# A change to a kernel

A Trainium2 kernel in Tile. Each change is traced through the code before it is run; then its result is given, and at the end why.

## The inputs

From the reference program:

~~~python
D_MODEL = 1024
BATCH = 1
SEQ = 1024
DEPTH = 1
HEAD_DIM = 64
BLOCK = 128
A_Q_HEADS = 16
A_KV_HEADS = 2
A_GROUP = A_Q_HEADS // A_KV_HEADS
A_WINDOW = 128
B_PATTERNS = ((128, 1), (512, 4), (2048, 16))
B_HEADS_PER_GROUP = 8
B_HEADS = B_HEADS_PER_GROUP * len(B_PATTERNS)
A_Q_W = A_Q_HEADS * HEAD_DIM
A_KV_W = A_KV_HEADS * HEAD_DIM
B_W = B_HEADS * HEAD_DIM
B_OUT_W = B_HEADS_PER_GROUP * HEAD_DIM
IN_W = A_Q_W + 2 * A_KV_W + 3 * B_W + 2 * D_MODEL
D_FF = -(-8 * D_MODEL // (3 * 256)) * 256
ROPE_THETA = 10000.0
LN_EPS = 1e-5
DEEPNORM_ALPHA = (2 * DEPTH) ** 0.25
DEEPNORM_BETA = (8 * DEPTH) ** -0.25
NEG_INF = -1e30
kernel_name = "hybrid_swa_sink_dilated_gated_deepnorm_adaln"
_drawn_inputs = setup_inputs
def setup_inputs(seed: int = 0) -> dict:
    key = jax.random.key(seed)
    ks = jax.random.split(key, 20)
    f32 = jnp.float32
    nrm = lambda k, shape, scale: jax.random.normal(k, shape, f32) * scale
    x = jax.random.normal(ks[0], (BATCH, SEQ, D_MODEL), f32)
    c = jax.random.normal(ks[1], (BATCH, D_MODEL), f32)
    offset = jax.random.randint(ks[2], (BATCH, 1), 0, 1024, dtype=jnp.int32)
    positions = offset + jnp.arange(SEQ, dtype=jnp.int32)[None, :]
    return {
        "x": x,
        "c": c,
        "positions": positions,
        "w_ada": nrm(ks[3], (DEPTH, D_MODEL, 6 * D_MODEL), 0.1 * D_MODEL ** -0.5),
        "b_ada": nrm(ks[4], (DEPTH, 6 * D_MODEL), 0.01),
        "w_in": nrm(ks[5], (DEPTH, D_MODEL, IN_W), D_MODEL ** -0.5),
        "sinks": nrm(ks[6], (DEPTH, A_Q_HEADS), 1.0),
        "w_branch_a": nrm(ks[7], (DEPTH, A_Q_W, D_MODEL), A_Q_W ** -0.5),
        "w_branch_b": nrm(ks[8], (DEPTH, B_OUT_W, D_MODEL), B_OUT_W ** -0.5),
        "w_o": nrm(ks[9], (DEPTH, D_MODEL, D_MODEL), DEEPNORM_BETA * D_MODEL ** -0.5),
        "ln1_g": 1.0 + nrm(ks[10], (DEPTH, D_MODEL), 0.02),
        "ln1_b": nrm(ks[11], (DEPTH, D_MODEL), 0.02),
        "w_gate_up": nrm(ks[12], (DEPTH, D_MODEL, 2 * D_FF), D_MODEL ** -0.5),
        "w_down": nrm(ks[13], (DEPTH, D_FF, D_MODEL), DEEPNORM_BETA * D_FF ** -0.5),
        "ln2_g": 1.0 + nrm(ks[14], (DEPTH, D_MODEL), 0.02),
        "ln2_b": nrm(ks[15], (DEPTH, D_MODEL), 0.02),
    }
def setup_inputs(seed=0):
    import zlib
    import numpy as np
    out = dict(_drawn_inputs(seed))
    spreads = {}
    factors = {'b_ada': 7.675,
     'sinks': 8.0,
     'ln1_g': 2.804,
     'ln1_b': 2.72,
     'ln2_g': 2.873,
     'ln2_b': 2.865}
    for name, (base, spread) in spreads.items():
        noise = np.random.default_rng([zlib.crc32(name.encode()), seed]).standard_normal(out[name].shape)
        drawn = base * np.exp(spread * noise) if base else spread * noise
        out[name] = __import__('jax').numpy.asarray(drawn.astype(out[name].dtype))
    for name, factor in factors.items():
        out[name] = (out[name] * factor).astype(out[name].dtype)
    return out
~~~

## The kernel

This version passes the check below. Parts that the changes do not touch are left out, as marked.

~~~python
import math
from contextlib import ExitStack
import numpy as np
import concourse.bass as bass
import concourse.tile as tile
from concourse import mybir
from concourse._compat import with_exitstack
F32 = mybir.dt.float32
F32R = mybir.dt.float32r
I32 = mybir.dt.int32
AF = mybir.ActivationFunctionType
OP = mybir.AluOpType
PSUM = bass.MemoryType.PSUM
DRAM = bass.MemoryType.DRAM
P = 128
T = 1024
D = 1024
KC = D // P
HD = 64
NB = T // P
TH = T // 2
A_PAIRS = 8
B_PAIRS = 4
B_DIL = (1, 4, 16)
D_FF = 2816
NF = D_FF // P
ALPHA = 2.0 ** 0.25
EPS = 1e-5
NEG = -1e30
QS = HD ** -0.5
TWO_PI = (6.28125, 0.0019350051879882812, 3.0199159819567866e-07)
PI_F = 3.1415925
ROUND = 12582912.0
SWAP16 = [(i + 16) % 32 for i in range(32)]
class Weights:
    def __init__(self, nc, pool, raw_bufs=3):
        self.nc, self.pool, self.ahead = nc, pool, raw_bufs
        self.jobs, self.raws, self.done, self.sent, self.used = [], {}, [], 0, 0
        self.limit, self.scaled = None, set()
    def add(self, src, kh, scale=None, dest=None):
        self.jobs.append((src, kh, scale, dest))
    def send(self):
        while self.sent < min(len(self.jobs) if self.limit is None else self.limit, len(self.done) + self.ahead):
            raw = self.pool.tile([P, 512], F32, name="w_raw", tag="w_raw", bufs=self.ahead)
            self.nc.sync.dma_start(raw, self.jobs[self.sent][0])
            self.raws[self.sent] = raw
            self.sent += 1
    def scale(self, i):
        scale = self.jobs[i][2]
        if scale is not None and i not in self.scaled:
            self.nc.gpsimd.tensor_tensor(self.raws[i], self.raws[i], scale(), op=OP.mult)
            self.scaled.add(i)
    def step(self):
# ... lines 54 to 60 left out
        if dest is None:
            hi, lo = [self.pool.tile([P, 512], F32R, name=s, tag=s, bufs=4) for s in ("w_hi", "w_lo")]
# ... lines 63 to 68 left out
    def prepare(self, pieces):
        while len(self.done) < min(self.used + pieces, len(self.jobs)):
            self.step()
    def take(self, pieces):
        self.prepare(pieces)
        got = self.done[self.used:self.used + pieces]
        self.used += pieces
        kh = got[0][2]
        n = 512 // kh
        return lambda k: [got[k // kh][s][:, (k % kh) * n:(k % kh + 1) * n] for s in range(2)]
@with_exitstack
def decoder_layer(ctx: ExitStack, tc: tile.TileContext, I, out, dbg=None):
    nc = tc.nc
    dbg = dbg or {}
    const = ctx.enter_context(tc.tile_pool(name="const", bufs=1))
    wpool = ctx.enter_context(tc.tile_pool(name="wpool", bufs=2))
    bigu = ctx.enter_context(tc.tile_pool(name="bigu", bufs=8))
    dram = ctx.enter_context(tc.tile_pool(name="dram", bufs=1, space=DRAM))
    ctx.enter_context(tc.manual_schedule())
    c_raw = const.tile([P, KC], F32, name="c_raw")
    nc.sync.dma_start(c_raw, I["c"])
    b_pp = const.tile([P, 48], F32, name="b_pp")
    ident = const.tile([P, P], F32, name="ident")
    ones = const.tile([P, P], F32, name="ones")
    nc.vector.memset(ones, 1.0)
    def split(hi, lo, src):
        nc.scalar.activation(hi, src, AF.Copy)
        nc.vector.tensor_tensor(lo, src, hi, op=OP.subtract)
    c_act = const.tile([P, KC], F32, name="c_act")
# ... lines 98 to 101 left out
    def wide(name, pool, halves=(0, 1)):
        ts = {(s, t, k): pool.tile([P, 4, TH], F32R, name=f"{name}{s}{t}{k}", tag="big")
              for t in halves for k in range(2) for s in range(2)}
        return lambda s, t, k: ts[s, t, k // 4][:, k % 4]
    u = wide("u", bigu)
    gates = {}
    def mac(ps, w, m, first, last):
        nc.tensor.matmul(ps, w[0], m[0], start=first, stop=False)
        nc.tensor.matmul(ps, w[0], m[1], start=False, stop=False)
        nc.tensor.matmul(ps, w[1], m[0], start=False, stop=last)
    ws = Weights(nc, wpool)
    EARLY = 3
    early_gate_dc, lead_gate_dc = 3, 6
    def add_chunk(src, pieces, kh, scale=None, dest=None):
        for i in range(pieces):
            ws.add(src[:, i * 512:(i + 1) * 512], kh, scale, dest)
# ... lines 118 to 143 left out
    def pair_dest(store, key, pool, name):
        def dest():
            if key not in store:
                store[key] = [pools[pool(key)].tile([P, 2, D], F32R, name=name, tag="big"), 0]
            hl, c = store[key]
            store[key][1] += 1
            return hl[:, 0, c * 512:(c + 1) * 512], hl[:, 1, c * 512:(c + 1) * 512]
        return dest
# ... lines 152 to 164 left out
    tab = ph1.enter_context(tc.tile_pool(name="tab", bufs=1, side="right"))
    ps_pj = ph1.enter_context(tc.tile_pool(name="ps_pj", bufs=2, space=PSUM))
    ps_s = ph1.enter_context(tc.tile_pool(name="ps_s", bufs=2, space=PSUM))
    ps_t = ph1.enter_context(tc.tile_pool(name="ps_t", bufs=2, space=PSUM))
    ps_o = ph1.enter_context(tc.tile_pool(name="ps_o", bufs=2, space=PSUM))
    cos_t = tab.tile([P, T], F32, name="cos_t")
    sin_t = tab.tile([P, T], F32, name="sin_t")
    mask = tab.tile([P, 3, P], F32, name="mask")
    mask_c = tab.tile([P, P], F32, name="mask_c")
    sinks = tab.tile([P, 16], F32, name="sinks")
    nsinks = tab.tile([P, 16], F32, name="nsinks")
    freq = tab.tile([P, 3], F32, name="freq")
    oa_d = dram.tile([A_PAIRS, P, T], F32, name="oa_d")
    ob_d = dram.tile([B_PAIRS, P, T], F32, name="ob_d")
    ga_d = dram.tile([KC, P, T], F32, name="ga_d")
    st_d = dram.tile([B_PAIRS, 3, 2, 2, T], F32, name="st_d")
    wt_d = dram.tile([B_PAIRS, 3, 2, T], F32, name="wt_d")
    wa_d = dram.tile([A_PAIRS, 2, T], F32, name="wa_d")
    h_d = dram.tile([NF, P, T], F32, name="h_d")
    early = {}
    early_src = [*range(EARLY), 46 + early_gate_dc]
    NE = len(early_src)
    with tc.tile_pool(name="pro", bufs=2) as pro:
        wa_t, xt_t, raw_t, early_w, mod_t, low_t = {}, {}, {}, {}, {}, {}
        def fetch(j):
            wa_t[j] = pro.tile([P, 2, D], F32, name="wa", bufs=4)
            xt_t[j] = pro.tile([P, T], F32, name="xt", bufs=4)
            if j == KC - 1:
                nc.sync.dma_start(xt_t[j], I["xT"][j])
            for s in range(2):
                nc.sync.dma_start(wa_t[j][:, s], I["w_ada_m"][j][:, s * D:(s + 1) * D])
            if j < KC - 1:
                nc.sync.dma_start(xt_t[j], I["xT"][j])
            if j == 0:
                nc.sync.dma_start(b_pp, I["b_ada_pp"])
        def fetch_early(e):
            raw_t[e] = pro.tile([P, T], F32, name="e_raw", bufs=NE)
            nc.sync.dma_start(raw_t[e], I["w_in"][early_src[e]])
# ... lines 203 to 209 left out
        diag = pro.tile([P, KC, P], F32, name="diag", bufs=1)
# ... lines 211 to 214 left out
        c_all = pro.tile([P, D], F32, name="c_all", bufs=1)
        pc = [ps_t.tile([P, TH], F32, name="pt") for _ in range(2)]
        def keep_warm(n):
            junk = ps_o.tile([P, TH], F32, name="po")
            for i in range(n):
                nc.tensor.matmul(junk[:, :P], ones, ones, start=i == 0, stop=i == n - 1)
# ... lines 221 to 225 left out
        def ada_sum(j):
            raw = pro.tile([P, 2], F32, name="mod_raw", bufs=2)
            mod_t[j] = mod = pro.tile([P, 2], F32, name="mod", bufs=3)
            for s in range(2):
                nc.vector.tensor_tensor_reduce(out=wa_t[j][:, s], in0=wa_t[j][:, s], in1=c_all, scale=1.0, scalar=0.0,
                                               op0=OP.mult, op1=OP.add, accum_out=raw[:, s:s + 1])
            nc.vector.tensor_tensor(mod, raw, b_pp[:, j:j + 9:8], op=OP.add)
            nc.vector.tensor_scalar(mod[:, 1:2], mod[:, 1:2], 1.0, None, op0=OP.add)
        def modulate(j):
            mod = mod_t.pop(j)
            ut = pro.tile([P, T], F32, name="ut", bufs=2)
            for t in range(2):
                if t == 0 or j in (0, KC - 1):
                    s = slice(t * TH, (t + 1) * TH if j in (0, KC - 1) else T)
                    nc.scalar.activation(ut[:, s], xt_t[j][:, s], AF.Identity, bias=mod[:, 0:1], scale=mod[:, 1:2])
                nc.scalar.activation(u(0, t, j), ut[:, t * TH:(t + 1) * TH], AF.Copy)
            low_t[j] = ut
        def low_parts(j):
            ut = low_t.pop(j)
            for t in range(2):
                nc.vector.tensor_tensor(u(1, t, j), ut[:, t * TH:(t + 1) * TH], u(0, t, j), op=OP.subtract)
        def first_macs(j):
            todo = [(e, k) for e in range(NE) if j >= early_from[e] for k in ([j] if j > early_from[e] else range(j + 1))]
            def mms(e, k, i, part):
                for t in range(2):
                    nc.tensor.matmul(early[e][t], early_w[e][k][i], u(part, t, k), start=(k == 0 and i == part == 0),
                                     stop=(k == KC - 1 and part == 1), skip_group_check=True)
            def high(e, k):
                mms(e, k, 0, 0)
                mms(e, k, 1, 0)
            def low(e, k):
                mms(e, k, 0, 1)
# ... lines 258 to 266 left out
        def table_steps():
# ... lines 268 to 271 left out
            nc.vector.tensor_scalar(turn, ang, 1.0 / (2.0 * math.pi), ROUND, op0=OP.mult, op1=OP.add)
            nc.vector.tensor_scalar(turn, turn, ROUND, None, op0=OP.subtract)
            yield
            nc.vector.scalar_tensor_tensor(ang, turn, -TWO_PI[0], ang, op0=OP.mult, op1=OP.add)
# ... lines 276 to 285 left out
        def early_split(j):
            hi, lo = [pro.tile([P, T], F32R, name=s, bufs=NE) for s in ("e_hi", "e_lo")]
            nc.scalar.activation(hi, raw_t[j], AF.Copy)
            nc.vector.tensor_tensor(lo, raw_t[j], hi, op=OP.subtract)
            early_w[j] = [[x[:, k * P:(k + 1) * P] for x in (hi, lo)] for k in range(KC)]
            pool = (ps_pj, ps_s, ps_o, ps_t)[j]
            early[j] = [pool.tile([P, TH], F32, name=("pj", "s", "po", "pt")[j]) for _ in range(2)]
# ... lines 293 to 324 left out
    att = ph1.enter_context(tc.tile_pool(name="att", bufs=2, side="right", reuse_waits="tile"))
# ... lines 326 to 328 left out
    def soon(n, fn):
        later.append([n, fn])
    def tick():
        for x in later:
            x[0] -= 1
        for x in [x for x in later if x[0] <= 0]:
            later.remove(x)
            x[1]()
    def flush():
        while later:
            tick()
    def gemm_u(ps, w, steps=(1, 5)):
        n = 0
        for t in range(2):
            for k in range(KC):
                mac(ps[t], w(k), (u(0, t, k), u(1, t, k)), k == 0, k == KC - 1)
                if k % 2:
                    if n in steps:
                        ws.step()
                    n += 1
                    yield t if k == KC - 1 else None
    def project(e, evacuate):
        if e in early:
            ps = early.pop(e)
            for t in range(2):
                evacuate(t, ps[t])
            return
        w = ws.take(2)
        ps = [ps_pj.tile([P, TH], F32, name="pj") for _ in range(2)]
        for t in gemm_u(ps, w):
            if t is not None:
                evacuate(t, ps[t])
            yield
    def by_residue(ap, r):
        return ap.rearrange("p (j r) -> p r j", r=r)
    def residue_half(ap, r, t):
        jn = TH // r
        return ap.rearrange("p (r j) -> p r j", r=r)[:, :, t * jn:(t + 1) * jn]
    def rotary(e, r, then):
        res = att.tile([P, T], F32, name="o", bufs=4) if e == 2 else att.tile([P, T], F32, name="r", bufs=1)
        def evacuate(t, ps):
            a = att.tile([P, TH], F32, name="ra", bufs=2)
            b = att.tile([P, TH], F32, name="rb", bufs=2)
            s = slice(t * TH, (t + 1) * TH)
            nc.vector.tensor_tensor(a, ps, cos_t[:, s], op=OP.mult)
            nc.vector.stream_shuffle(b, ps, SWAP16)
            eng = nc.vector if t and e < EARLY else nc.gpsimd
            eng.tensor_tensor(b, b, sin_t[:, s], op=OP.mult)
            eng.tensor_tensor(residue_half(res, r, t), by_residue(a, r), by_residue(b, r), op=OP.add)
            if t:
                then(res)
        return project(e, evacuate)
    LO, HI = slice(0, 64), slice(64, 128)
    def q_stacks(e, r, box):
        def stack(res, h):
            own, other = ((LO, HI), (HI, LO))[h]
            q = att.tile([P, T], F32R, name="qs", bufs=4)
            nc.scalar.activation(q[own], res[own], AF.Copy)
            nc.vector.tensor_tensor(q[other], res[own], q[own], op=OP.subtract)
            box.setdefault("q", []).append(q)
        def then(res):
            for h in range(2):
                soon(2 + h + (4 if e < EARLY else 0), lambda h=h: stack(res, h))
        return rotary(e, r, then)
    def k_stacks(e, r, box):
        def stack(res, h):
            own, other = ((LO, HI), (HI, LO))[h]
            kh = att.tile([P, T], F32R, name="kh", bufs=4)
            kl = att.tile([P, T], F32R, name="kl", bufs=4)
            nc.scalar.activation(kh[own], res[own], AF.Copy)
            nc.sync.dma_start(kh[other].bitcast(F32), kh[own].bitcast(F32))
            nc.vector.tensor_tensor(kl[own], res[own], kh[own], op=OP.subtract)
            nc.sync.dma_start(kl[other].bitcast(F32), kl[own].bitcast(F32))
            box.setdefault("kh", []).append(kh)
            box.setdefault("kl", []).append(kl)
        def then(res):
            for h in range(2):
                soon(2 + h + (2 if e < EARLY else 0), lambda h=h: stack(res, h))
        return rotary(e, r, then)
    def values(e, r, box):
        vt = att.tile([P, T], F32, name="vt", bufs=1)
        box["v"] = v = att.tile([P, NB, P], F32, name="v", bufs=2)
        def turn(h):
            pt = ps_t.tile([P, 4, P], F32, name="pt")
            for i in range(4):
                nc.tensor.transpose(pt[:, i, :], vt[:, (4 * h + i) * P:(4 * h + i + 1) * P], ident)
            nc.vector.tensor_copy(v[:, 4 * h:4 * h + 4, :], pt)
        def evacuate(t, ps):
            nc.scalar.activation(residue_half(vt, r, t), by_residue(ps, r), AF.Copy)
            if t:
                soon(2, lambda: turn(0))
                soon(3, lambda: turn(1))
        return project(e, evacuate)
    def scores(un, qr):
        box, prev, st = un["box"], un["prev"], un["st"]
        probs = att.tile([P, 2, 2, 2, P], F32, name="probs", bufs=2)
        un["probs", qr] = probs
        khs, kls = (box["kh"], box["kl"]) if "kv" not in un else ([kv_a["kh"][un["kv"]]] * 2, [kv_a["kl"][un["kv"]]] * 2)
        pss = [ps_s.tile([P, 2, 2, P], F32, name="s") for _ in range(2)]
        blocks = [(i, 2 * qr + i, 0 if prev(2 * qr + i) else 1) for i in range(2)]
        for i, b, lo in blocks:
            for h in range(2):
                for n, ks in enumerate((khs, kls)):
                    nc.tensor.matmul(pss[h][:, i, lo:], box["q"][h][:, b * P:(b + 1) * P],
                                     ks[h][:, (b - 1 + lo) * P:(b + 1) * P], start=i == 0 and n == 0,
                                     stop=i == 1 and n == 1, skip_group_check=True)
        for h in range(2):
            for i, b, lo in blocks:
# ... lines 437 to 440 left out
    def exponentials(un, qr):
        prev, st, probs = un["prev"], un["st"], un["probs", qr]
        for h in range(2):
            for i in range(2):
                b = 2 * qr + i
                pr = probs[:, h, i, 0 if prev(b) else 1:]
                nc.scalar.activation(pr, pr, AF.Exp, scale=-1.0, bias=st[:, 0, h, b:b + 1], accum_out=st[:, 1, h, b:b + 1])
    def slots_of(un, b0, b1):
        slots = []
        for b in range(b0, b1):
            if un["prev"](b):
                slots.append((b, b - 1))
            slots.append((b, b))
        return slots
    def turn_probs(un, qr):
        probs, half = un.pop(("probs", qr)), qr // 2
        if qr % 2 == 0:
            un["pts", half] = att.tile([P, 2, 8, P], F32, name="ptsb", bufs=2)
# ... lines 459 to 461 left out
        for h in range(2):
            if not (h and together):
                pt = ps_t.tile([P, 4, P], F32, name="pt")
            o = n if h and together else 0
            for i, (b, kb) in enumerate(part):
                nc.tensor.transpose(pt[:, o + i, :], probs[:, h, b - 2 * qr, int(kb == b)], ident)
# ... lines 468 to 471 left out
    def weigh(un, half):
        slots = slots_of(un, 4 * half, 4 * half + 4)
        jobs, i = [], 0
        while i < len(slots):
            b, kb = slots[i]
            n = 2 if i + 1 < len(slots) and slots[i + 1][1] == kb else 1
            jobs.append((kb, i, n, (b - 4 * half) * P))
            i += n
        po = ps_o.tile([P, TH], F32, name="po")
        pts = un.pop(("pts", half))
        if half == 0:
            un["o"] = att.tile([P, T], F32, name="o", bufs=4)
        v = kv_a["v"] if "kv" in un else un["box"]["v"]
        for ji, (kb, i, n, c0) in enumerate(jobs):
            for h in range(2):
                c = un["kv"] if "kv" in un else h
                nc.tensor.matmul(po[(LO, HI)[h], c0:c0 + n * P], v[:, kb, c * 64:(c + 1) * 64], pts[:, h, i:i + n, :],
                                 start=(ji == 0), stop=(ji == len(jobs) - 1), skip_group_check=True)
        nc.scalar.activation(un["o"][:, half * TH:(half + 1) * TH], po, AF.Copy)
    def tok(ap, r):
        return ap.rearrange("p (r j) -> p j r", r=r)
    def nat(ap, r):
        return ap.rearrange("p (j r) -> p j r", r=r)
    def send_stats(un):
        p, g = un["b"]
        pt = ps_t.tile([P, 4, P], F32, name="pt")
        nc.tensor.transpose(pt[:32, 0, :], un["st"].rearrange("p a h b -> p (a h b)"), ident)
        sr = att.tile([32, P], F32, name="sr", bufs=2)
        nc.vector.tensor_copy(sr, pt[:32, 0, :])
        nc.sync.dma_start(st_d[p, g].rearrange("a h (b q) -> (a h b) q", q=P), sr)
    outs, sums = {}, {}
    def keep_sums(un):
        p, st = un["a"], un["st"]
        es = att.tile([P, 2, NB], F32, name="es", bufs=2)
        for h in range(2):
            nc.scalar.activation(es[:, h], st[:, 0, h], AF.Exp, bias=un["sink"](h, sinks))
        nc.vector.tensor_tensor(es, es, st[:, 1], op=OP.add)
        nc.vector.reciprocal(es, es)
        sums["es", p] = es
    def send_sums(p):
        es = sums.pop(("es", p))
        pt = ps_t.tile([P, 4, P], F32, name="pt")
        nc.tensor.transpose(pt[:16, 0, :], es.rearrange("p h b -> p (h b)"), ident)
        sr = att.tile([32, P], F32, name="sr", bufs=2)
        nc.vector.tensor_copy(sr[:16], pt[:16, 0, :])
        side(p)[0].dma_start(wa_d[p].rearrange("h (b q) -> (h b) q", q=P), sr[:16])
    def fetch_bcast(key, src):
        wb = att.tile([P, T], F32, name="wb", bufs=1) if key != A_PAIRS - 1 else att.tile([P, T], F32, name="vt", bufs=1)
        for h in range(2):
            side(key)[0].dma_start(wb[h * 64:(h + 1) * 64], src[h:h + 1].to_broadcast([64, T]))
        sums[key] = wb
    def side(p):
        return (nc.gpsimd, nc.gpsimd) if p == A_PAIRS - 1 else (nc.sync, nc.vector)
    def scale_a(p):
        o = outs.pop(p)
        side(p)[1].tensor_tensor(o, o, sums.pop(p), op=OP.mult)
        side(p)[0].dma_start(oa_d[p], o)
        if "oa" in dbg:
            nc.sync.dma_start(dbg["oa"][p], o)
    def combine_load(p):
        buf = att.tile([P, T], F32, name="cst", bufs=1)
        sums[p] = buf
        st = buf[:16, :6 * P].rearrange("p (g s q) -> p g s q", g=3, s=2)
        for g, r in enumerate(B_DIL):
            for s in range(2):
                for h in range(2):
                    src = st_d[p, g, s, h].rearrange("(r b j) -> b r j", r=r, b=NB)
                    nc.sync.dma_start(st[h * 8:(h + 1) * 8, g, s].rearrange("p (r j) -> p r j", r=r), src)
    def combine_shares(p):
        buf = sums[p]
        st = buf[:16, :6 * P].rearrange("p (g s q) -> p g s q", g=3, s=2)
        nmx = buf[:16, 6 * P:7 * P]
        nc.vector.tensor_tensor(nat(nmx, 4), nat(st[:, 0, 0], 4), tok(st[:, 1, 0], 4), op=OP.min)
        nc.vector.tensor_tensor(nat(nmx, 16), nat(nmx, 16), tok(st[:, 2, 0], 16), op=OP.min)
        for g, r in enumerate(B_DIL):
            nc.vector.tensor_tensor(tok(st[:, g, 0], r), nat(nmx, r), tok(st[:, g, 0], r), op=OP.subtract)
        nc.scalar.activation(st[:, :, 0], st[:, :, 0], AF.Exp)
    def combine_weights(p):
# ... lines 550 to 561 left out
    def combine_apply(p, g):
        og, o0, r = outs[p, g], outs[p, 0], B_DIL[g]
        nc.vector.tensor_tensor(og, og, sums.pop((p, g)), op=OP.mult)
        if g:
            eng = nc.gpsimd if p == B_PAIRS - 1 else nc.vector
            eng.tensor_tensor(nat(o0, r), nat(o0, r), tok(og, r), op=OP.add)
        if g == 2:
            nc.sync.dma_start(ob_d[p], o0)
            if "ob" in dbg:
                nc.sync.dma_start(dbg["ob"][p], o0)
# ... lines 572 to 581 left out
    def sigmoid_half(dst, ps):
        nc.scalar.activation(dst, ps, AF.Tanh, scale=0.5)
        nc.vector.tensor_scalar(dst, dst, 0.5, 0.5, op0=OP.mult, op1=OP.add)
    def act_sigmoid(dst, ps):
        nc.scalar.activation(dst, ps, AF.Tanh, scale=0.5)
        nc.scalar.activation(dst, dst, AF.Copy, bias=0.5, scale=0.5)
    def stream():
        for n, un in enumerate(units):
# ... lines 590 to 600 left out
            if n == 0:
                g = att.tile([P, T], F32, name="wb", bufs=1)
                yield from project(46 + lead_gate_dc, lambda t, ps: act_sigmoid(g[:, t * TH:(t + 1) * TH], ps))
                nc.sync.dma_start(ga_d[lead_gate_dc], g)
        for dc in tail_gates:
            g = att.tile([P, T], F32, name="r", bufs=1)
# ... lines 607 to 612 left out
    def pump(upto):
        while progress[0] < min(upto, total):
            next(flow)
            progress[0] += 1
            tick()
    def unit(n):
        return units[n] if 0 <= n < len(units) else {}
    def tasks(n, i):
        last = unit(n - 1)
        if "b" in last and i == 0:
            send_stats(last)
            if last["b"][1] == 2:
                combine_load(last["b"][0])
        parts = (combine_shares, combine_weights, lambda p: fetch_bcast((p, 0), wt_d[p, 0]))
        if "b" in last and last["b"][1] == 2 and i > (last["b"][0] == B_PAIRS - 1):
            parts[i - 1 - (last["b"][0] == B_PAIRS - 1)](last["b"][0])
        if "a" in last and i == 2:
            send_sums(last["a"])
        if "a" in last and i == 3:
            fetch_bcast(last["a"], wa_d[last["a"]])
        last = unit(n - 2)
        if last.get("b", (0, 0))[1] == 2:
# ... lines 635 to 637 left out
            if (p < B_PAIRS - 1) <= i < 3:
                fetch_bcast((p, i), wt_d[p, i])
        if "a" in last and i == 0:
            scale_a(last["a"])
    LEAD = 6
# ... lines 643 to 645 left out
    g_early = att.tile([P, T], F32, name="cst", bufs=1)
# ... lines 647 to 651 left out
    for s in range(len(subs) + 2):
# ... lines 653 to 655 left out
        at = lambda x: pump(min(int(start + (stop - start) * (i + x) / 4), total - 1))
        if s < len(subs):
            un, qr = subs[s]
            if qr == 0:
                un["st"] = att.tile([P, 2, 2, NB], F32, name="st", bufs=3)
# ... lines 661 to 688 left out
    zp = ctx.enter_context(tc.tile_pool(name="zp", bufs=2, side="right", reuse_waits="tile"))
    misc = ctx.enter_context(tc.tile_pool(name="misc", bufs=1, side="right", reuse_waits="tile"))
    pools["low"] = low = ctx.enter_context(tc.tile_pool(name="low", bufs=6, reuse_waits="tile"))
    ph2b = ExitStack()
    mix = ph2b.enter_context(tc.tile_pool(name="mix", bufs=2, reuse_waits="tile"))
    ps2x = ExitStack()
    ps_2 = ps2x.enter_context(tc.tile_pool(name="ps_2", bufs=8, space=PSUM, reuse_waits="tile"))
    merged = [zp.tile([P, 4, T], F32, name="zt", tag="zt") for _ in range(2)]
    def mrg(dc, t):
        return merged[dc // 4][:, dc % 4, t * TH:(t + 1) * TH]
    o_src = [oa_d[p] for p in range(A_PAIRS)] + [ob_d[p] for p in range(B_PAIRS)]
    o_raws, o_sent = [], [0]
    def send_parts(upto):
        while o_sent[0] < min(upto, len(o_src)) and len(o_raws) < 2:
            raw = mix.tile([P, T], F32, name="o_raw", bufs=2)
            nc.sync.dma_start(raw, o_src[o_sent[0]])
            o_raws.append(raw)
            o_sent[0] += 1
    def o_parts(b):
        parts = []
        for k in range(4):
            send_parts(4 * b + 4)
            hl = low.tile([P, 2, T], F32R, name="o_hl", tag="big")
            split(hl[:, 0], hl[:, 1], o_raws.pop(0))
            parts.append(hl)
        return parts
    shsc = misc.tile([P, 2, KC], F32, name="shsc")
    def ada_steps():
        for m in (2, 3, 4, 5):
            acc = mix.tile([P, T], F32, name="acc", bufs=1)
            raws = {}
            for k in range(KC + 1):
                if k < KC:
                    raws[k] = mix.tile([P, T], F32, name="a_raw", bufs=2)
                    nc.sync.dma_start(raws[k], I["w_ada"][k * P:(k + 1) * P, m * D:(m + 1) * D])
                if k == 1:
                    nc.vector.tensor_scalar(acc, raws[0], c_act[:, 0:1], None, op0=OP.mult)
                elif k > 1:
                    nc.vector.scalar_tensor_tensor(acc, raws[k - 1], c_act[:, k - 1:k], acc, op0=OP.mult, op1=OP.add)
                yield
            yield
            if m in (2, 5):
                gt = (mix if m == 2 else misc).tile([P, T], F32, name=f"gate{m}", bufs=1)
                nc.sync.dma_start(gt, I["b_ada"][:, m * D:(m + 1) * D].to_broadcast([P, D]))
                for t in range(2):
                    s = slice(t * TH, (t + 1) * TH)
                    ps = ps_2.tile([P, TH], F32, name="p2")
# ... lines 736 to 739 left out
            else:
                ps = ps_2.tile([P, TH], F32, name="p2")
# ... lines 742 to 748 left out
    def make_gate(i, *steps, kept=False):
        g = mix.tile([P, T], F32, name="gt", bufs=2)
        gts[i] = g
        if i in (*made_early, bridge) and not kept:
            nc.sync.dma_start(g, ga_d[i - 8])
            return
        ps = [ps_2.tile([P, TH], F32, name="p2") for _ in range(2)]
        for n, t in enumerate(gemm_u(ps, ws.take(2), *steps)):
            if n % 4 == 2 and not kept:
                next(ada, None)
            if t is not None:
# ... lines 760 to 762 left out
    def merge(b, dc, t, ps, g):
        m = mrg(dc, t)
        if b == 0:
            nc.scalar.activation(m, ps, AF.Copy)
        elif b == 1:
            nc.vector.tensor_tensor(m, m, ps, op=OP.add)
            nc.gpsimd.tensor_tensor(m, m, g[:, t * TH:(t + 1) * TH], op=OP.mult)
        else:
            tmp = mix.tile([P, TH], F32, name="gy", tag="half", bufs=4)
            nc.vector.tensor_tensor(tmp, ps, g[:, t * TH:(t + 1) * TH], op=OP.mult)
            nc.gpsimd.tensor_tensor(m, m, tmp, op=OP.add)
    mg = None
    send_parts(2)
    def split_merged(dcs):
        for dc in dcs:
            for t in range(2):
                split(mg(0, t, dc), mg(1, t, dc), mrg(dc, t))
                if "mg" in dbg:
                    nc.sync.dma_start(dbg["mg"][dc * P:(dc + 1) * P, t * TH:(t + 1) * TH], mrg(dc, t))
    for kind, i in order:
# ... lines 783 to 798 left out
        ps = [ps_2.tile([P, TH], F32, name="p2") for _ in range(2)]
# ... lines 800 to 815 left out
    def norm_params(n):
        gb = misc.tile([P, 2, D], F32, name="gb", tag="gb")
        for i, s in enumerate("gb"):
            nc.sync.dma_start(gb[:, i], I[f"ln{n}_{s}"].to_broadcast([P, D]))
        return gb
    bst = {}
    def half_stats(tb, eh):
        if eh == 0:
            bst[tb] = misc.tile([P, 2, 6], F32, name="bst", bufs=3)
        nc.vector.bn_stats(bst[tb][:, eh], zrow(tb)[:, eh * 512:(eh + 1) * 512])
    def moments(tb):
        mv = misc.tile([P, 2], F32, name="bmv", bufs=3)
        nc.vector.bn_aggr(mv, bst.pop(tb))
        rs = misc.tile([P, 2], F32, name="brs", bufs=3)
        nc.vector.tensor_scalar(rs[:, 0:1], mv[:, 1:2], EPS, None, op0=OP.add)
        nc.scalar.activation(rs[:, 0:1], rs[:, 0:1], AF.Sqrt)
        return mv, rs
    def norm_quick(tb, gb, dst=None):
        z = zrow(tb)
        mv, rs = moments(tb)
        nc.vector.scalar_tensor_tensor(z, z, mv[:, 0:1], gb[:, 0], op0=OP.subtract, op1=OP.mult)
        nc.vector.reciprocal(rs[:, 0:1], rs[:, 0:1])
        for c in ((slice(0, D),) if dst is None else (slice(0, 512), slice(512, D))):
            nc.vector.scalar_tensor_tensor(z[:, c], z[:, c], rs[:, 0:1], gb[:, 1, c], op0=OP.mult, op1=OP.add)
            if dst is not None:
                nc.sync.dma_start(dst[tb * P:(tb + 1) * P, c], z[:, c])
    def norm_shared(tb, gb, dst):
        z = zrow(tb)
        mv, rs = moments(tb)
        nc.vector.reciprocal(rs[:, 0:1], rs[:, 0:1])
        nc.vector.scalar_tensor_tensor(rs[:, 1:2], mv[:, 0:1], -1.0, rs[:, 0:1], op0=OP.mult, op1=OP.mult)
        nc.scalar.activation(z, z, AF.Identity, bias=rs[:, 1:2], scale=rs[:, 0:1])
        def finish():
            nc.vector.tensor_tensor(z, z, gb[:, 0], op=OP.mult)
            nc.gpsimd.tensor_tensor(z, z, gb[:, 1], op=OP.add)
            nc.sync.dma_start(dst[tb * P:(tb + 1) * P], z)
        return finish
    zt = [zp.tile([P, 4, T], F32, name="zt", tag="zt") for _ in range(2)]
    def zrow(tb):
        return zt[tb // 4][:, tb % 4, :]
    def m_blk(k, tb):
        c = slice((tb % 4) * P, (tb % 4 + 1) * P)
        return mg(0, tb // 4, k)[:, c], mg(1, tb // 4, k)[:, c]
    xr_t, XB = {}, (4, 6)
    def fetch_x(tb, eh, pool):
        xr_t[tb, eh] = pool.tile([P, 512], F32, name="xr", tag="half" if eh == 0 else "r", bufs=XB[eh])
        nc.sync.dma_start(xr_t[tb, eh], I["x"][tb * P:(tb + 1) * P, eh * 512:(eh + 1) * 512])
    def residual(ps, tb, eh):
        nc.vector.scalar_tensor_tensor(zrow(tb)[:, eh * 512:(eh + 1) * 512], xr_t.pop((tb, eh)), ALPHA, ps,
                                       op0=OP.mult, op1=OP.add)
    banks = [ps_2.tile([P, TH], F32, name="p2") for _ in range(NB)]
    for tb in range(XB[0]):
        fetch_x(tb, 0, mix)
    for kp in range(4):
        w = ws.take(2)
        for k2 in range(2):
            k = 2 * kp + k2
            for tb in range(NB):
                mac(banks[tb], m_blk(k, tb), w(k2), k == 0, k == KC - 1)
                if tb == 1 or (tb == 5 and k >= 2):
                    ws.step()
    for tb in range(NB):
# ... lines 878 to 883 left out
    gx = ctx.enter_context(tc.tile_pool(name="gx", bufs=2, side="right", reuse_waits="tile"))
    x2_ctx = ExitStack()
    x2p = x2_ctx.enter_context(tc.tile_pool(name="x2p", bufs=1, side="right", reuse_waits="tile"))
    ps_f = ctx.enter_context(tc.tile_pool(name="ps_f", bufs=6, space=PSUM, reuse_waits="tile"))
    ps_x = ctx.enter_context(tc.tile_pool(name="ps_x", bufs=2, space=PSUM, reuse_waits="tile"))
    lnpp = misc.tile([P, 2, KC], F32, name="lnpp")
# ... lines 890 to 892 left out
    def normalize(tb):
        z = zrow(tb)
        mv, rs = moments(tb)
        nc.vector.reciprocal(rs[:, 0:1], rs[:, 0:1])
        nc.vector.scalar_tensor_tensor(rs[:, 1:2], mv[:, 0:1], -1.0, rs[:, 0:1], op0=OP.mult, op1=OP.mult)
        nc.scalar.activation(z, z, AF.Identity, bias=rs[:, 1:2], scale=rs[:, 0:1])
    def gain(tb, gb1):
        nc.gpsimd.tensor_tensor(zrow(tb), zrow(tb), gb1[:, 0], op=OP.mult)
        nc.gpsimd.tensor_tensor(zrow(tb), zrow(tb), gb1[:, 1], op=OP.add)
    def turned(dst, t, dc):
        px = ps_x.tile([P, 4, P], F32, name="px")
        for i in range(4):
            nc.tensor.transpose(px[:, i, :], zt[t][:, i, dc * P:(dc + 1) * P], ident)
        nc.scalar.activation(dst, px.rearrange("p a b -> p (a b)"), AF.Identity,
                             bias=lnpp[:, 1, dc:dc + 1], scale=lnpp[:, 0, dc:dc + 1])
    B = {}
    def operand(name, pool):
        B[name] = [pool.tile([P, 4, TH], F32R, name=f"{name}{s}", tag="big") for s in ("h", "l")]
    def split_to(name, k, src, eng=None):
        hi, lo = B[name]
        nc.scalar.activation(hi[:, k], src, AF.Copy)
        (eng or nc.vector).tensor_tensor(lo[:, k], src, hi[:, k], op=OP.subtract)
    raw11 = low.tile([P, 4, TH], F32, name="raw11", tag="big")
    raw21 = x2p.tile([P, 4, TH], F32, name="raw21")
    def early_input(dc):
        name, raw, k = ("b11", raw11, dc) if dc < 4 else ("b21", raw21, dc - 4)
        if name not in B:
            operand(name, bigu)
        turned(raw[:, k], 0, dc)
        split_to(name, k, raw[:, k], nc.gpsimd)
    raws, sums_w, ready = {}, {}, []
    def g_load(p, both=True):
        r1 = gx.tile([P, T], F32, name="r1", bufs=2)
        nc.sync.dma_start(r1, I["w_gate_up"][p])
        r2 = None
        if both:
            r2 = gx.tile([P, T], F32, name="r2", bufs=2)
            nc.sync.dma_start(r2, I["w_gate_up"][NF + p])
        raws[p] = (r1, r2)
    H0, H1 = slice(0, 512), slice(512, 1024)
    def g_sums(p, step):
        r1, r2 = raws[p]
        tt = nc.gpsimd.tensor_tensor
        if step == 0:
            s1 = gx.tile([P, 512], F32, name="s1", bufs=1)
            s2 = gx.tile([P, 512], F32, name="s2", bufs=1)
            sums_w[p] = (s1, s2)
            tt(s1, r2[:, H0], r2[:, H1], op=OP.add)
        elif step == 1:
            tt(sums_w[p][1], sums_w[p][0], r1[:, H0], op=OP.subtract)
        elif step == 2:
            tt(r2[:, H0], r1[:, H0], r2[:, H0], op=OP.subtract)
        else:
            tt(r1[:, H1], r1[:, H1], sums_w[p][1], op=OP.subtract)
    PRODUCTS = ("b11", "b21", "t2", "t1", "t3", "b22", "t4")
    def g_source(p, i):
        r1, r2 = raws[p]
        return (lambda: r1[:, H0], lambda: r1[:, H1], lambda: sums_w[p][1], lambda: sums_w[p][0],
                lambda: r2[:, H0], lambda: r1[:, H1], lambda: r2[:, H1])[i]()
    def g_split(p, i):
        hi, lo = [wpool.tile([P, 512], F32R, name=s, tag=s, bufs=4) for s in ("w_hi", "w_lo")]
        split(hi, lo, g_source(p, i))
        ready.append((hi, lo))
    def product(ps, i, first):
        hi, lo = ready.pop(0)
        b = B[PRODUCTS[i]]
        for k in range(4):
            c = slice(k * P, (k + 1) * P)
            for n, (w, m) in enumerate(((hi, b[0]), (hi, b[1]), (lo, b[0]))):
                nc.tensor.matmul(ps, w[:, c], m[:, k], start=first and k == 0 and n == 0, stop=k == 3 and n == 2,
                                 skip_group_check=True)
    EARLY_PAIRS = 3
    INPUT_AT = {5: (2, 4, 6), 6: (1, 3, 5), 7: (2, 5)}
    input_dc = iter(range(KC))
    fetch_x(0, 1, x2p)
    fetch_x(1, 1, x2p)
    for tb in range(NB):
        half_stats(tb, 0)
        ps = ps_f.tile([P, TH], F32, name="pf")
        for k in range(KC):
            mac(ps, m_blk(k, tb), w_late[k // 2](k % 2), k == 0, k == KC - 1)
            if k in INPUT_AT.get(tb, ()):
                early_input(next(input_dc))
        residual(ps, tb, 1)
# ... lines 977 to 983 left out
        if tb in (4, 5):
            g_split(tb - 4, 0)
            g_split(tb - 4, 1)
        if tb == 5:
            g_load(2, False)
            g_load(0)
        if tb == 6:
            for step in range(3):
                g_sums(0, step)
    acc = {}
    for p in range(EARLY_PAIRS):
        acc[p] = [ps_f.tile([P, TH], F32, name="pf") for _ in range(2)]
    for name, pool in (("t2", bigu), ("t1", bigu), ("t3", low), ("b22", low)):
        operand(name, pool)
    raw_t2 = low.tile([P, 4, TH], F32, name="raw_t2", tag="big")
    spare = misc.tile([P, 4, TH], F32, name="spare", tag="gb")
    late, gated = {}, {}
    def late_input(k):
        r12, r22 = [spare[:, 2 + i] if k == 3 else x2p.tile([P, TH], F32, name="r", tag="r", bufs=6) for i in range(2)]
        turned(r12, 1, k)
        turned(r22, 1, k + 4)
        late[k] = r12, r22
        nc.vector.tensor_tensor(raw11[:, k], r12, raw11[:, k], op=OP.subtract)
        nc.vector.tensor_tensor(raw_t2[:, k], r22, raw11[:, k], op=OP.subtract)
        split_to("t2", k, raw_t2[:, k])
    def late_rest(name, k):
        r12, r22 = late[k]
        if name == "t1":
            split_to("t1", k, raw11[:, k])
            nc.gpsimd.tensor_tensor(r12, r22, r12, op=OP.subtract)
        elif name == "t3":
            split_to("t3", k, r12)
        elif name == "b22":
            split_to("b22", k, r22)
        else:
            split_to("t4", k, raw21[:, k])
    def early_gate(p):
        gated[p] = wpool.tile([P, TH], F32, name="w_raw", tag="w_raw", bufs=3) if p == 0 else spare[:, p - 1]
        nc.scalar.activation(gated[p], acc[p][0], AF.Copy)
        nc.vector.tensor_tensor(gated[p], gated[p], acc[p][1], op=OP.add)
    product(acc[0][0], 0, True)
    g_split(2, 0)
    product(acc[0][1], 1, True)
    g_split(2, 1)
    g_load(1)
    for k, (p, i) in enumerate(((1, 0), (1, 1), (2, 0), (2, 1))):
        late_input(k)
        if k:
            late_rest("t1", k - 1)
        product(acc[p][i], i, True)
        if k == 1:
            g_split(0, 2)
        if k in (0, 2):
            early_gate(k // 2)
    late_rest("t1", 3)
    g_split(0, 3)
    jobs = [(p, i) for p in range(NF) for i in range(2 if p < EARLY_PAIRS else 0, 7)]
    prepared = [2]
    def g_prepare(upto):
        while prepared[0] < min(upto, len(jobs)):
            p, i = jobs[prepared[0]]
            if i == 5:
                g_sums(p, 3)
            g_split(p, i)
            prepared[0] += 1
    hs, h_raw = {}, {}
    def h_load(f):
        h_raw[f] = gx.tile([P, T], F32, name="h_raw", tag="r1" if f % 2 else "r2", bufs=2)
        nc.sync.dma_start(h_raw[f], h_d[f])
    def h_prepare(f):
        hs[f] = pools[down_pool(f)].tile([P, 2, T], F32R, name="h", tag="big")
        split(hs[f][:, 0], hs[f][:, 1], h_raw.pop(f))
    n = 0
    for p in range(NF):
        ps = dict(zip("ab", acc.pop(p))) if p in acc else {}
        if p == 1:
            x2_ctx.close()
            ev = ctx.enter_context(tc.tile_pool(name="ev", bufs=1, side="right", reuse_waits="tile"))
        s, g = {}, [None, None]
        def kept(name):
            if p:
                return ev.tile([P, TH], F32, name=name, bufs=4 if name == "g" else 1)
            return x2p.tile([P, TH], F32, name="r", tag="r", bufs=6)
        for i in range(7):
            if p == 0 and i == 2:
                late_rest("t3", 0)
                early_gate(2)
            elif (p, i) in jobs:
                g_prepare(n + 3)
            bank = "abacaca"[i]
            if bank not in ps:
                ps[bank] = ps_f.tile([P, TH], F32, name="pf")
            if (p, i) in jobs:
                product(ps[bank], i, i in (0, 1, 3))
                n += 1
# ... lines 1079 to 1082 left out
                    g[i // 2] = kept("g")
                    nc.scalar.activation(g[i // 2], x, AF.Copy)
            if p == 0 and i == 2:
                for k in range(1, 4):
                    late_rest("t3", k)
                operand("t4", low)
                g_prepare(n + 2)
            if i in (3, 4):
                s[i] = kept(f"c{i}")
                nc.scalar.activation(s[i], x, AF.Copy)
            if i in (1, 5):
                t = i // 5
                if t or p not in gated:
                    nc.vector.tensor_tensor(g[t], g[t], x, op=OP.add)
                nc.scalar.activation(g[t], g[t], AF.Silu)
            if i == 4:
                nc.gpsimd.tensor_tensor(s[4], s[4], s[3], op=OP.add)
            if i == 6:
                nc.vector.tensor_tensor(g[0], g[0], x, op=OP.mult)
                nc.vector.tensor_tensor(g[1], g[1], s[4], op=OP.mult)
                for t in range(2):
                    nc.sync.dma_start(h_d[p][:, t * TH:(t + 1) * TH], g[t])
            if p == 0 and i in (3, 4):
                for k in range(4):
                    if i == 3:
                        nc.vector.tensor_tensor(raw21[:, k], raw21[:, k], raw_t2[:, k], op=OP.subtract)
                    late_rest({3: "b22", 4: "t4"}[i], k)
            if p + 1 < NF:
                if i == 4 and p + 2 < NF:
                    g_load(p + 2)
                if i in (2, 3, 4):
                    g_sums(p + 1, i - 2)
                if p == NF - 2 and i == 5:
                    ws.limit = None
                    ws.send()
            else:
# ... lines 1119 to 1126 left out
                for _ in range({2: 2, 3: 1, 5: 1}.get(i, 0)):
                    ws.step()
            if p == EARLY_PAIRS and i == 0:
                gb1 = norm_params(1)
            if i == 6 and EARLY_PAIRS <= p < EARLY_PAIRS + NB:
                gain(p - EARLY_PAIRS, gb1)
    gb2 = norm_params(2)
    f0, ends, nxt = 0, [], 3
    for gi, n in enumerate(groups):
# ... lines 1136 to 1143 left out
        for tb in range(NB):
# ... lines 1145 to 1152 left out
            for eh in range(2):
                es = slice(eh * 512, (eh + 1) * 512)
                pd = ps_f.tile([P, TH], F32, name="pf")
# ... lines 1156 to 1160 left out
                if last:
                    half_stats(tb, eh)
                    if eh == 0 and tb:
                        ends.pop(0)()
            if last:
# ... lines 1166 to 1169 left out
def _chunks(w, kc):
    n = w.shape[1] // P
    return np.ascontiguousarray(w.reshape(kc, P, n, P).transpose(2, 1, 0, 3).reshape(n, P, kc * P))
# ... lines 1173 to 1177 left out
    def rot(w):
        return w.reshape(D, -1, HD)[:, :, perm].reshape(D, -1)
# ... lines 1180 to 1221 left out
def kernel(**inputs):
# ... lines 1223 to 1227 left out
    for name, a in arrays.items():
        a = np.ascontiguousarray(a)
        feed[f"in_{name}"] = a
        aps[name] = nc.dram_tensor(f"in_{name}", a.shape, mybir.dt.from_np(a.dtype), kind="ExternalInput").ap()
    out = nc.dram_tensor("out", (T, D), F32, kind="ExternalOutput").ap()
# ... lines 1233 to 1237 left out
~~~

## The check

Each version is built for the chip and then run in the instruction-level simulator with its race detector on. The run must end, and the outputs must be finite and agree with the reference within bounds. A version can fail by a data race, a semaphore race, a deadlock, NaN or inf, wrong values, a read of memory that it has not written, or a refusal by the build. The simulator fills memory that was never written with NaN and refuses most reads of bytes that still belong to an earlier tile. Tile gives a tile its slot at its first write; tiles of one tag take their slots in the order in which the code first writes them, while other ready work may be reordered; a deadlock over slots is found when the kernel is built.

## Change 1, to the kernel above

~~~diff
--- before.py
+++ after.py
@@ -962,7 +962,7 @@
                 nc.tensor.matmul(ps, w[:, c], m[:, k], start=first and k == 0 and n == 0, stop=k == 3 and n == 2,
                                  skip_group_check=True)
     EARLY_PAIRS = 3
-    INPUT_AT = {5: (2, 4, 6), 6: (1, 3, 5), 7: (2, 5)}
+    INPUT_AT = {4: (7,), 5: (4, 6), 6: (3, 5, 7), 7: (3, 5)}
     input_dc = iter(range(KC))
     fetch_x(0, 1, x2p)
     fetch_x(1, 1, x2p)
@@ -987,7 +987,7 @@
         if tb == 5:
             g_load(2, False)
             g_load(0)
-        if tb == 6:
+        if tb == 7:
             for step in range(3):
                 g_sums(0, step)
     acc = {}
@@ -1005,12 +1005,13 @@
         late[k] = r12, r22
         nc.vector.tensor_tensor(raw11[:, k], r12, raw11[:, k], op=OP.subtract)
         nc.vector.tensor_tensor(raw_t2[:, k], r22, raw11[:, k], op=OP.subtract)
-        split_to("t2", k, raw_t2[:, k])
     def late_rest(name, k):
         r12, r22 = late[k]
-        if name == "t1":
+        if name == "t2":
+            split_to("t2", k, raw_t2[:, k])
+            nc.gpsimd.tensor_tensor(r12, r22, r12, op=OP.subtract)
+        elif name == "t1":
             split_to("t1", k, raw11[:, k])
-            nc.gpsimd.tensor_tensor(r12, r22, r12, op=OP.subtract)
         elif name == "t3":
             split_to("t3", k, r12)
         elif name == "b22":
@@ -1028,15 +1029,20 @@
     g_load(1)
     for k, (p, i) in enumerate(((1, 0), (1, 1), (2, 0), (2, 1))):
         late_input(k)
-        if k:
+        if k in (1, 2):
             late_rest("t1", k - 1)
+        late_rest("t2", k)
+        if k > 1:
+            late_rest("t3", k - 2)
         product(acc[p][i], i, True)
-        if k == 1:
-            g_split(0, 2)
-        if k in (0, 2):
-            early_gate(k // 2)
-    late_rest("t1", 3)
-    g_split(0, 3)
+        if k == 0:
+            early_gate(0)
+        else:
+            g_split(0, k + 1) if k < 3 else None
+    for k in (2, 3):
+        late_rest("t1", k)
+    for k in (2, 3):
+        late_rest("t3", k)
     jobs = [(p, i) for p in range(NF) for i in range(2 if p < EARLY_PAIRS else 0, 7)]
     prepared = [2]
     def g_prepare(upto):
@@ -1065,11 +1071,10 @@
                 return ev.tile([P, TH], F32, name=name, bufs=4 if name == "g" else 1)
             return x2p.tile([P, TH], F32, name="r", tag="r", bufs=6)
         for i in range(7):
-            if p == 0 and i == 2:
-                late_rest("t3", 0)
-                early_gate(2)
-            elif (p, i) in jobs:
+            if (p, i) in jobs:
                 g_prepare(n + 3)
+            if (p, i) in ((0, 5), (1, 4)):
+                early_gate(p + 1)
             bank = "abacaca"[i]
             if bank not in ps:
                 ps[bank] = ps_f.tile([P, TH], F32, name="pf")
@@ -1083,10 +1088,7 @@
                     g[i // 2] = kept("g")
                     nc.scalar.activation(g[i // 2], x, AF.Copy)
             if p == 0 and i == 2:
-                for k in range(1, 4):
-                    late_rest("t3", k)
                 operand("t4", low)
-                g_prepare(n + 2)
             if i in (3, 4):
                 s[i] = kept(f"c{i}")
                 nc.scalar.activation(s[i], x, AF.Copy)
@@ -1094,7 +1096,8 @@
                 t = i // 5
                 if t or p not in gated:
                     nc.vector.tensor_tensor(g[t], g[t], x, op=OP.add)
-                nc.scalar.activation(g[t], g[t], AF.Silu)
+                if t or p:
+                    nc.scalar.activation(g[t], g[t], AF.Silu)
             if i == 4:
                 nc.gpsimd.tensor_tensor(s[4], s[4], s[3], op=OP.add)
             if i == 6:
@@ -1102,11 +1105,13 @@
                 nc.vector.tensor_tensor(g[1], g[1], s[4], op=OP.mult)
                 for t in range(2):
                     nc.sync.dma_start(h_d[p][:, t * TH:(t + 1) * TH], g[t])
-            if p == 0 and i in (3, 4):
+            if p == 0 and i in (2, 3):
                 for k in range(4):
                     if i == 3:
                         nc.vector.tensor_tensor(raw21[:, k], raw21[:, k], raw_t2[:, k], op=OP.subtract)
-                    late_rest({3: "b22", 4: "t4"}[i], k)
+                    late_rest({2: "b22", 3: "t4"}[i], k)
+            if p == 0 and i == 4:
+                nc.scalar.activation(g[0], g[0], AF.Silu)
             if p + 1 < NF:
                 if i == 4 and p + 2 < NF:
                     g_load(p + 2)
~~~

### Trace

1. The hunks, in order.
   - `INPUT_AT` becomes 1+2+3+2 = 8 calls of `early_input`, the first at tb 4, k 7. It touches `raw11`, `raw21`, b11/b21 and ps_x.
   - `g_sums(0, 0..2)` moves from tb 6 to tb 7 (`s1`, `s2`, `r2`).
   - The t2 split leaves `late_input`. `late_rest("t2")` now also holds the gpsimd rewrite of `r12`.
   - The loop over k gets a new order of t1, t2, t3, `early_gate(0)`, `g_split(0, 2)` and `g_split(0, 3)`.
   - `early_gate(1)` and `early_gate(2)` move to (0,5) and (1,4); both the t3 work and `g_prepare(n + 2)` leave p 0, i 2.
   - Silu of `g[0]` for p 0 moves from i 1 to i 4.
   - b22 moves from i 3 to i 2, and t4 from i 4 to i 3. The `raw21` subtraction stays at i 3.

2. Does the earlier `early_input(0)` have its inputs? It transposes `zt[0][:, i, ...]`, which is rows 0 to 3. Their second-half residuals are issued at the end of tb 0 to 3, before tb 4, k 7. The calls of `normalize` sit in the left-out lines after `residual(ps, tb, 1)`, so whether row 3 is normalized by then cannot be read. Nothing is concluded from it. Each dc from 0 to 7 is taken once, and dc 4 to 7 fill `raw21`.

3. Do the weight splits keep step with `ready.pop(0)`? After tb 5, `ready` is (0,0),(0,1),(1,0),(1,1). Two products and two splits leave (1,0),(1,1),(2,0),(2,1). The loop pops these in that order and appends (0,2) at k 1 and (0,3) at k 2. `prepared = [2]` matches. At p 0, i 2, `g_prepare(3)` adds (0,4); at i 3, `g_prepare(4)` adds (0,5). Tag w_hi has 4 slots: (0,2) takes the slot of (1,0), (0,3) that of (1,1), (0,4) that of (2,0) and (0,5) that of (2,1). Each product that frees a slot is already written. The FIFO holds.

4. The sums: `g_sums(0, 0..2)` at tb 7 is still before `g_split(0, 2)` reads `s2`. `g_sums(0, 3)` reads `s2` at the start of i 3, while the next `s2` is first written at the end of i 3 by `g_sums(1, 1)`. `s1` of p 1 is written at i 2, after `g_split(0, 3)`. With one slot each, both turnovers come after the last read.

5. Is `r12` overwritten too soon? `late_input(k)` reads it for `raw11`, and `raw_t2` uses `r22`. Only then does `late_rest("t2", k)` write `r12 = r22 - r12`. t3(0) is at k 2, t3(1) at k 3, and t3(2), t3(3) are after the loop, so each follows its rewrite. t1 gets k 0, 1, 2, 3 once each. These dependences are seen by Tile, and the values agree with the old ones.

6. Tag "r" of x2p, 6 slots: `late_input(0..2)` takes six; k 3 uses `spare[:, 2]` and `spare[:, 3]`. At i 2 `kept("g")` needs one, and `r12` of k 0, 1, 2 are all dead after t3. c3 and c4 take the other two. There is room without waiting for b22.

7. Does postponing `early_gate` starve ps_f? Six banks are held by acc[0..2]. `early_gate(0)` reads `acc[0][1]`, so bank c of p 0 takes that slot at i 3. `early_gate(1)` at (0,5) precedes (1,2), which adds onto `acc[1][0]`; `early_gate(2)` at (1,4) precedes `acc.pop(2)` and (2,2). At p 1, c can use a bank of p 0. `gated[1]` and `gated[2]` lie in `spare[:, 0]` and `spare[:, 1]`, apart from slices 2 and 3, and `norm_params(1)` waits until p 3. No bank is short.

8. Silu: at i 1 with p 0, t is 0 and `if t or p` skips it; at i 4 it runs once on `g[0]`; at i 5 `g[1]` gets its own. The multiplication at i 6 is after both. No element is activated twice. How `g[0]` is bound is in left-out lines, but it was needed by i 1 before as well.

9. The t4 move, tag "big" of `low`, `bufs=6`. The tiles in first-write terms are `raw11`, `raw_t2`, t3h, t3l, b22h, b22l: six slots. `operand("t4", low)` asks for two more, t4h and t4l, which can only take the slots of `raw11` and `raw_t2`. `raw11` had its last read in `late_rest("t1", 3)`, so t4h can have that slot. Is `raw_t2` dead when t4l is first written?

10. Before the change, i 3 ran all four `raw21[:, k] - raw_t2[:, k]`, and t4 was first written at i 4, after the fourth read. Now both are at i 3 in one loop. By hand:
   - k 0: DVE reads `raw_t2[:, 0]`; ScalarE writes t4h[:, 0], its first write, in the slot of `raw11`; DVE writes t4l[:, 0], its first write, and needs the slot of `raw_t2`.
   - k 1: DVE reads `raw_t2[:, 1]`.
   - k 3: DVE reads `raw_t2[:, 3]`, and only after this is the tile released.

   t4l at k 0 thus waits for a release that depends on three DVE instructions written behind it on the same engine.

11. Can something else break the circle? No third slot exists in the tag, by step 9. The pending hi/lo tiles of t3 and b22 cannot be released, as their products for p 0 come later still. The subtractions for k 1 to 3 do not depend on t4l, so a free scheduler could lift them ahead. The kernel however enters `tc.manual_schedule()`, and both sides of the circle are `nc.vector` instructions (`split_to` gets no `eng` here). The Trainium skill gives VectorE a strict FIFO queue, so a blocked t4l write that is placed first would hold the later reads for ever. Whether the scheduler in this mode lifts the three reads is builder behaviour not printed; the written order points to a cycle met at build.

12. Weighing. The FIFO of weight splits, the "r" slots, the ps_f banks, the sums and Silu all close. Row 3's normalization before the earlier transpose stays unseen and is not charged. The ranking fault is the interleaved t4 split: the first write of t4l at k 0 needs the slot of `raw_t2`, which is still to be read at k 1, 2 and 3 on the same engine. It comes before any run, since slots are resolved at build. The forecast is a deadlock over slots of tag "big" in `low`, with a reordering by the scheduler as the one way out.

Verdict before the run: it deadlocks (chance of passing: 24 in 100).

### Result

The version deadlocked.

~~~text
DeadlockException: Deadlock detected!
Tile t4l_10456 (needed by I-10490, InstTensorTensor from kernel.py::914) is waiting for a slot of tag 'big' of pool 'low' (bufs=6); all of that tag's slots are held by b22h_10248, b22l_10249, raw_t2_10250, t3h_10246, t3l_10247, t4h_10455.
Tile r2_10523 (needed by I-10524, InstDMACopy from kernel.py::930) is waiting for a slot of tag 'r2' (without tag= or offset=, a tile's tag is its name) of pool 'gx' (bufs=2); all of that tag's slots are held by r2_10113, r2_10286.
If the tiles on a line above must be live at the same time, raise bufs= for their tag or give some of them another tag.
  line 1238, in kernel: with tile.TileContext(nc) as tc:
~~~

## Trying a fix

Step 10 found it: t4l_10456 is `operand("t4", low)`'s second tile, and raw_t2_10250 keeps the sixth 'big' slot for the subtractions of k 1 to 3. r2_10523, `g_load(2)` at i 4, waits behind it. All four subtractions must precede the first t4 split.

~~~diff
--- before.py
+++ after.py
@@ -1107,7 +1107,8 @@
                     nc.sync.dma_start(h_d[p][:, t * TH:(t + 1) * TH], g[t])
             if p == 0 and i in (2, 3):
+                if i == 3:
+                    for k in range(4):
+                        nc.vector.tensor_tensor(raw21[:, k], raw21[:, k], raw_t2[:, k], op=OP.subtract)
                 for k in range(4):
-                    if i == 3:
-                        nc.vector.tensor_tensor(raw21[:, k], raw21[:, k], raw_t2[:, k], op=OP.subtract)
                     late_rest({2: "b22", 3: "t4"}[i], k)
             if p == 0 and i == 4:
~~~

At i 3 all reads of `raw_t2` now stand before t4l's first write, so its slot comes free. The split of (0, 6) at i 4 can then run and free the r2 tile of p 0 for `g_load(2)`. No tile is added and the values are the same. What the deadlock may have hidden is `early_input` at tb 4, k 7: if left-out lines normalize row 3 later than that, values come out wrong. That keeps the forecast below certainty. Chance of passing: 80 in 100.

The patched version passed the check.

The run confirms that with all four subtractions ahead of the first t4 split the build completes and the values hold; the patched version was not run on a chip. The patch cures the fault for the check and adds no wait between engines by itself. It gives up only the per-k interleaving of subtraction and split; t4 stays at `i == 3`. The forecast's worry about row 3 rested on left-out lines, and the run met no fault there.

## Why change 1 failed

The rule that decides is the stated check: Tile gives a tile its slot at its first write, and a slot that cannot come free is found missing when the kernel is built. A slot comes free only after every access of its old tile. In this build the later subtractions were not moved ahead of the waiting write, so with both on `nc.vector` under `tc.manual_schedule()` the last read of `raw_t2` has to be written before the first write of `t4l`, as long as `low` keeps six slots for these tiles. Before the change the four subtractions ran at `i == 3` and t4 was split at `i == 4`, which kept that order.

On a chip. The build stops while the instructions are being ordered, so no program exists and nothing reaches a chip.

The trace in hindsight. The forecast was right, and by the true cause. Steps 9 to 11 decided it, and they hold. Step 11 left open whether the scheduler would lift the three reads; the result shows that it did not. Step 2 rested on left-out lines about row 3's normalization; the patched version keeps the same `INPUT_AT`, and its run met no fault there. The message's second line, on `r2`, was not foreseen; it went away with the first, which bears out that it was downstream.

To carry over. When a split is moved into a loop that still reads a tile whose slot its output must inherit, check that the last trip's read is written before the first trip's write of the new tile. Count the holders of the tag at that first write.
